# A change to a kernel

A Trainium2 kernel in Tile for eight cores. Each change is traced through the code before it is run; then its result is given, and at the end why.

## The inputs

From the reference program:

~~~python
D_MODEL = 1024
BATCH = 1
SEQ = 256
DEPTH = 2
N_MIXERS = 2
EPS = 1e-6
NSA_HEADS = 16
NSA_KV_GROUPS = 4
NSA_HEAD_DIM = 64
NSA_Q_DIM = NSA_HEADS * NSA_HEAD_DIM
NSA_KV_DIM = NSA_KV_GROUPS * NSA_HEAD_DIM
NSA_IN_COLS = NSA_Q_DIM + 6 * NSA_KV_DIM + 3 * NSA_HEADS
CMP_BLOCK = 32
CMP_STRIDE = 16
CMP_HIDDEN = 256
SEL_BLOCK = 64
SEL_TOP_N = 16
WINDOW = 512
Q_BLOCK = 128
SEL_Q_CHUNK = 16
REL_BUCKETS = 32
REL_MAX_DIST = 128
SSD_EXPAND = 2
SSD_D_INNER = SSD_EXPAND * D_MODEL
SSD_HEAD_DIM = 64
SSD_HEADS = SSD_D_INNER // SSD_HEAD_DIM
SSD_GROUPS = 8
SSD_STATE = 128
SSD_CONV = 4
SSD_CHUNK = 128
SSD_CONV_DIM = SSD_D_INNER + 2 * SSD_GROUPS * SSD_STATE
SSD_IN_COLS = SSD_D_INNER + SSD_CONV_DIM + SSD_HEADS
DT_MIN = 1e-3
DT_MAX = 1e-1
MLP_HIDDEN = 4 * D_MODEL
N_NSA_LAYERS = (DEPTH + 1) // 2
N_SSD_LAYERS = DEPTH // 2
kernel_name = 'nsa_mamba2_interleaved_trunk'
~~~

The reference program's inputs, by name, type and shape, before any split over the cores:

~~~text
x: bfloat16 [1, 256, 1024]
norm_mix_w: bfloat16 [2, 1024]
norm_mlp_w: bfloat16 [2, 1024]
rel_table: bfloat16 [32, 16]
nsa_w_in: bfloat16 [1, 1024, 2608]
nsa_q_gain: bfloat16 [1, 64]
nsa_k_gain: bfloat16 [1, 64]
cmp_pe_k: bfloat16 [1, 32, 64]
cmp_w1_k: bfloat16 [1, 32, 64, 256]
cmp_w2_k: bfloat16 [1, 256, 64]
cmp_pe_v: bfloat16 [1, 32, 64]
cmp_w1_v: bfloat16 [1, 32, 64, 256]
cmp_w2_v: bfloat16 [1, 256, 64]
nsa_w_out: bfloat16 [1, 1024, 1024]
ssd_w_in: bfloat16 [1, 1024, 6176]
ssd_conv_w: bfloat16 [1, 4, 4096]
ssd_conv_b: bfloat16 [1, 4096]
ssd_dt_bias: bfloat16 [1, 32]
ssd_a_log: bfloat16 [1, 32]
ssd_d: bfloat16 [1, 32]
ssd_norm_w: bfloat16 [1, 2048]
ssd_w_out: bfloat16 [1, 2048, 1024]
mlp_w_up: bfloat16 [2, 1024, 4096]
mlp_w_down: bfloat16 [2, 4096, 1024]
~~~

## The kernel

This version passes the check below.

~~~python
import math
import ml_dtypes
import numpy as np
import concourse.bass as bass
from concourse import mybir
ALL = ("core_a", "core_b", "hbm")
BF = mybir.dt.bfloat16
F32 = mybir.dt.float32
FR = mybir.dt.float32r
ACT = mybir.ActivationFunctionType
OP = mybir.AluOpType
AX = mybir.AxisListType
ENG = mybir.EngineType
GROUPS = [list(range(8))]
EPS = 1e-6
NEG = -1e30
def input_shard_spec():
    return {
        "nsa_w_out": (None, None, ALL),
        "ssd_w_out": (None, None, ALL),
        "mlp_w_up": (None, None, ALL),
        "mlp_w_down": (None, None, ALL),
    }
def _bucket(dist):
    d = np.maximum(dist, 0)
    df = np.maximum(d, 1).astype(np.float32)
    large = 16 + (np.log(df / np.float32(16)) / np.float32(math.log(8.0)) * np.float32(16)).astype(np.int32)
    large = np.minimum(large, 31)
    return np.where(d < 16, d, large)
C_ID, C_M31, C_NID, C_U, C_ONE, C_U2, C_L, C_END = 0, 128, 130, 258, 386, 514, 642, 770
def _consts():
    c = np.zeros((128, C_END), np.float32)
    i = np.arange(128)
    c[:, C_ID:C_ID + 128] = np.eye(128)
    c[:, C_NID:C_NID + 128] = -np.eye(128)
    u = (i[:, None] <= i[None, :]).astype(np.float32)
    c[:, C_U:C_U + 128] = u
    c[:, C_ONE:C_ONE + 128] = 1.0
    c[:, C_U2:C_U2 + 128] = u
    c[:, C_L:C_L + 128] = (i[:, None] > i[None, :])
    c[:, C_M31] = (i >= 31)
    c[:, C_M31 + 1] = 1.0
    return c.astype(ml_dtypes.bfloat16)
def _onehot():
    c = np.zeros((33, 512), np.float32)
    dist = 255 - np.arange(512)
    bk = np.where(dist >= 0, _bucket(dist), 32)
    c[bk, np.arange(512)] = 1.0
    return c.astype(ml_dtypes.bfloat16)
def kernel(tc, ins, outs):
    nc = tc.nc
    with tc.sbuf_pool(name="sb", bufs=1) as sb, tc.psum_pool(name="ps", bufs=8) as psp:
        with tc.manual_schedule(engines={ENG.PE, ENG.Activation, ENG.DVE, ENG.SP}):
            rx = {}
            for n, w in (("o", 128), ("x1", 128), ("h10", 256), ("h11", 256), ("x2", 128), ("y", 256), ("x3", 128),
                         ("h30", 256), ("h31", 256), ("x4", 128)):
                for a in range(2):
                    rx[n, a] = sb.tile([128, 8, w], BF, name=f"rx_{n}{a}", tag=f"rx_{n}{a}")
            with tc.collective(replica_groups=GROUPS, shared_outs=[t[:] for t in rx.values()], sems=len(rx)) as cc:
                _body(tc, nc, ins, outs[0], sb, psp, cc, rx)
def _body(tc, nc, ins, out, sb, psp, cc, rcv):
    V, S, G, PE, DQ = nc.vector, nc.scalar, nc.gpsimd, nc.tensor, nc.sync
    H = range(2)
    def T(name, shape, dt=BF, tag=None):
        return sb.tile(shape, dt, name=name, tag=tag or name)
    def bank(dt=F32):
        return psp.tile([128, 512 if dt == F32 else 1024], dt, name="bk", tag="bk")
    def mm(o, l, r, st, sp):
        PE.matmul(o, lhsT=l, rhs=r, start=st, stop=sp)
    def coll(dst, src, **kw):
        recv = sems.pop(0)
        n = cc.remote_dma_broadcast_einops(dst, src, remote_sem=recv, **kw)
        cc.wait_inc(recv, n, acquire=[dst])
    def ag(dst, src):
        coll(dst, src, repeat="R p f -> S p R f")
    sems = list(cc.sems)
    S.preload_act_table_set("natural_log_exp_and_others")
    pid = DQ.partition_id()
    gidx = pid // 2
    pidg = G.partition_id()
    cst = nc.inline_tensor(_consts(), name="kconst")
    ohc = nc.inline_tensor(_onehot(), name="kbucket")
    cb = T("cb", [128, C_END])
    x_sb = T("x_sb", [128, 2, 1024])
    xr = ins["x"][0].rearrange("(a p) f -> p a f", p=128)
    nrm = T("nrm", [32, 128])
    S.dma_start(out=x_sb[:, 0], in_=xr[:, 0])
    S.dma_start(out=cb[:, 0:C_NID], in_=cst[:, 0:C_NID])
    S.dma_start(out=nrm[0:16, :], in_=ins["norm_mix_w"].rearrange("l (c d) -> (l c) d", d=128))
    S.dma_start(out=nrm[16:32, :], in_=ins["norm_mlp_w"].rearrange("l (c d) -> (l c) d", d=128))
    window = []
    small = []
    def later(o, i):
        small.append((o, i))
    def bulk(o, i):
        d = DQ.dma_start(out=o, in_=i)
        if len(window) >= 3:
            tc.add_manual_dep(d.ins, window[-3], mybir.DependencyInfo(
                mybir.DependencyClass.Sync, mybir.DependencyReason.DATA), reason="bulk load window")
        window.append(d.ins.name)
        if small:
            o, i = small.pop(0)
            DQ.dma_start(out=o, in_=i)
    w_in = T("w_in", [128, 8, 512])
    wi = ins["nsa_w_in"][0].rearrange("(c p) n -> p c n", p=128)
    DQ.dma_start(out=w_in[:, :, 0:128], in_=wi[:, :, bass.ds(pid * 128, 128)])
    tab = T("tab", [33, 2])
    G.memset(tab[32:33, :], NEG)
    DQ.dma_start(out=tab[0:32, :], in_=ins["rel_table"][:, bass.ds(pid * 2, 2)])
    oh = T("oh", [33, 512])
    DQ.dma_start(out=oh[:], in_=ohc[:, :])
    def load_kv(j, i, f=bulk):
        f(w_in[:, :, 128 + 64 * j:192 + 64 * j], wi[:, :, bass.ds(gidx * 64 + (1024 + 256 * i), 64)])
    load_kv(0, 2, DQ.dma_start)
    load_kv(1, 4, DQ.dma_start)
    DQ.dma_start(out=x_sb[:, 1], in_=xr[:, 1])
    load_kv(2, 0)
    load_kv(3, 1)
    DQ.dma_start(out=cb[:, C_NID:C_U], in_=cst[:, C_NID:C_U])
    w1 = T("w1", [128, 32, 256])
    for q in range(4):
        for j, n in enumerate(("cmp_w1_k", "cmp_w1_v")):
            bulk(w1[64 * j:64 * j + 64, 8 * q:8 * q + 8], ins[n][0, 8 * q:8 * q + 8].rearrange("l d e -> d l e"))
    w2 = T("w2", [128, 2, 2, 64])
    load_kv(4, 3)
    DQ.dma_start(out=w2[:, 0], in_=ins["cmp_w2_k"][0].rearrange("(a p) d -> p a d", p=128))
    DQ.dma_start(out=w2[:, 1], in_=ins["cmp_w2_v"][0].rearrange("(a p) d -> p a d", p=128))
    load_kv(5, 5)
    DQ.dma_start(out=cb[:, C_U:C_END], in_=cst[:, C_U:C_END])
    w_o = T("w_o", [128, 8, 128])
    wor = ins["nsa_w_out"][0].rearrange("(r p) n -> p r n", p=128)
    xo_sb = T("xo_sb", [128, 2, 128])
    def load_up(l, up):
        u = ins["mlp_w_up"][l].rearrange("(c p) n -> p c n", p=128)
        for q in range(4):
            bulk(up[:, 2 * q:2 * q + 2], u[:, 2 * q:2 * q + 2])
    def load_dn(l, dn):
        d = ins["mlp_w_down"][l].rearrange("(r p m) n -> p r m n", p=128, m=4)
        for q in range(4):
            bulk(dn[q // 2][:, 2 * (q % 2):2 * (q % 2) + 2], d[:, 2 * q:2 * q + 2])
    pg = T("pg", [34, 128])
    for i in H:
        src = ins["nsa_k_gain" if i else "nsa_q_gain"]
        G.dma_start(out=pg[32 + i:33 + i, :].rearrange("p (r d) -> p r d", r=2),
                    in_=src[0:1, :].unsqueeze(1).to_broadcast([1, 2, 64]))
    G.dma_start(out=pg[0:32, 0:64], in_=ins["cmp_pe_k"][0])
    G.dma_start(out=pg[0:32, 64:128], in_=ins["cmp_pe_v"][0])
    wg48 = T("wg48", [128, 8, 48])
    G.dma_start(out=wg48[:], in_=wi[:, :, 2560:2608])
    ident = cb[:, C_ID:C_ID + 128]
    nident = cb[:, C_NID:C_NID + 128]
    ones = cb[:, C_ONE:C_ONE + 128]
    onec = cb[:, C_ONE:C_ONE + 1]
    U = cb[:, C_U:C_U + 128]
    wrm = T("wrm", [128, 128])
    V.memset(wrm[:], 0.0)
    epst = T("epst", [128, 1], F32)
    V.memset(epst[:], EPS)
    def warm(n, w=512):
        b = bank()
        for _ in range(n):
            mm(b[:, 0:w].rearrange("p (n k) -> p n k", k=128), wrm[:],
               wrm[:].unsqueeze(1).to_broadcast([128, w // 128, 128]), True, True)
    qz = T("qz", [128, 2, 256], FR)
    kk = T("kk", [128, 2, 256], FR)
    kcT = T("kcT", [128, 128], FR)
    va = T("va", [128, 2, 2, 65])
    V.memset(qz[:].bitcast(F32), 0.0)
    V.memset(kcT[:].bitcast(F32), 0.0)
    V.memset(va[:, :, :, 64:65], 1.0)
    vca = T("vca", [16, 65])
    V.memset(vca[:, 64:65], 1.0)
    pre = T("pre", [128, 4, 260])
    V.memset(pre[:, :, 0:4], 0.0)
    warm(7)
    idf = T("idf", [128, 128], F32)
    xps = {}
    def xtrans(a):
        for q in H:
            b = xps[a, q] = bank(BF)
            for c in range(4):
                PE.transpose(b[:, c * 128:(c + 1) * 128], x_sb[:, a, (4 * q + c) * 128:(4 * q + c + 1) * 128], ident)
    xT = [[T(f"x{'hl'[q]}{a}", [128, 4, 128], FR) for q in H] for a in H]
    wfq = T("wfq", [128, 8, 256], FR)
    wfc = T("wfc", [128, 8, 128], FR)
    wfv = T("wfv", [128, 8, 134], FR)
    ssq = T("ssq", [128, 2], F32)
    ms = T("ms", [128, 2], F32)
    ems = T("ems", [128, 2], F32)
    lnm = T("lnm", [128, 2], F32)
    rx = T("rx", [128, 2], F32)
    nrx = T("nrx", [128, 2], F32)
    junk = T("junk", [128, 1024])
    def xevac(a, q, eng):
        o = xT[a][q][:].rearrange("p c t -> p (c t)")
        if eng is S:
            S.copy(o, xps[a, q][:, 0:512])
        else:
            V.tensor_copy(o, xps[a, q][:, 0:512])
    def fold_in(eng, o, lo, hi):
        eng.tensor_tensor(o, w_in[:, :, lo:hi], nw[:, 0:8].unsqueeze(2).to_broadcast([128, 8, hi - lo]), OP.mult)
    def xsq(a):
        S.activation(junk[:], x_sb[:, a, :], ACT.Square, accum_out=ssq[:, a:a + 1])
    def xstat(a):
        s = slice(a, a + 1)
        V.tensor_scalar(ms[:, s], ssq[:, s], 1.0 / 1024, EPS, OP.mult, OP.add)
        V.tensor_scalar(ems[:, s], ms[:, s], EPS, None, OP.mult)
        S.activation(lnm[:, s], ms[:, s], ACT.Ln)
        S.activation(rx[:, s], lnm[:, s], ACT.Exp, scale=-0.5)
        S.activation(nrx[:, s], rx[:, s], ACT.Copy, scale=-1.0)
    nw = T("nw", [128, 32], F32)
    peg = T("peg", [128, 34], F32)
    gq = T("gq", [128, 1], F32)
    gk = peg[:, 33:34]
    def norm_cols():
        b = bank(BF)
        PE.transpose(b[:, 0:32], nrm[:], ident[0:32, 0:32])
        V.tensor_copy(nw[:], b[:, 0:32])
    def gain_cols():
        b = bank(BF)
        PE.transpose(b[:, 0:34], pg[:], ident[0:34, 0:34])
        V.tensor_copy(peg[:], b[:, 0:34])
        V.tensor_scalar(gq[:], b[:, 32:33], 0.125, None, OP.mult)
    skew = nc.dram_tensor("skew", [2 * 128 * 512], BF)
    Tb = T("Tb", [128, 2, 400])
    tabb = T("tabb", [33, 2, 128])
    vrow = T("vrow", [128, 2, 512])
    def toeplitz():
        for h in H:
            b = bank()
            mm(b[:], tabb[:, h, :], oh[:], True, True)
            S.copy(vrow[:, h, :], b[:])
        G.dma_start(out=skew[:].rearrange("(h p i) -> p h i", h=2, p=128), in_=vrow[:])
    def toeplitz_read():
        for h in H:
            o = h * 128 * 512 + 127
            G.dma_start(out=Tb[:, h, :], in_=skew[o:o + 128 * 511].rearrange("(p i) -> p i", i=511)[:, 0:400])
    pbk, pbc, pbv = [None, None], [None, None], [None, None]
    qb = [bank(), bank()]
    def proj(o, a, w):
        for c in range(8):
            mm(o, xT[a][c // 4][:, c % 4], w(c), c == 0, c == 7)
    def proj_qk(a):
        proj(qb[a][:, 0:256], a, lambda c: wfq[:, c, :])
    def proj_c(a):
        pbc[a] = bank()
        proj(pbc[a][:, 0:128], a, lambda c: wfc[:, c, :])
    def proj_v(a):
        pbv[a] = bank()
        proj(pbv[a][:, 0:134], a, lambda c: wfv[:, c, :])
    def fold_g():
        G.tensor_tensor(wfv[:, :, 128:134].rearrange("p c (i h) -> p c i h", i=3),
                        wg48[:].rearrange("p c (i h) -> p c i h", i=3)[:, :, :, bass.ds(pidg * 2, 2)],
                        nw[:, 0:8].unsqueeze(2).unsqueeze(3).to_broadcast([128, 8, 3, 2]), OP.mult)
    sq = T("sq", [128, 2, 256], F32)
    s4 = T("s4", [128, 2, 4], F32)
    r4 = T("r4", [128, 2, 4], F32)
    qn = T("qn", [128, 2, 2, 64], F32)
    kn = T("kn", [128, 2, 2, 2, 64], F32)
    kcv = T("kcv", [128, 2, 128], F32)
    ge = T("ge", [128, 2, 6], F32)
    gate = T("gate", [128, 2, 6], F32)
    kcA = T("kcA", [128, 256])
    kcB = T("kcB", [128, 256])
    def norm_rows(a):
        ps = qb[a][:, 0:256]
        S.activation(sq[:, a], ps, ACT.Square)
        V.tensor_reduce(s4[:, a], sq[:, a].rearrange("p (g d) -> p g d", d=64), AX.X, OP.add)
        S.activation(r4[:, a], s4[:, a], ACT.Ln, scale=1.0 / 64, bias=ems[:, a:a + 1])
        S.activation(r4[:, a], r4[:, a], ACT.Exp, scale=-0.5)
        V.tensor_tensor(qn[:, a], ps[:, 0:128].rearrange("p (g d) -> p g d", d=64),
                        r4[:, a, 0:2].unsqueeze(2).to_broadcast([128, 2, 64]), OP.mult)
        for br in H:
            V.tensor_scalar(kn[:, a, br], ps[:, 128 + 64 * br:192 + 64 * br].unsqueeze(1).to_broadcast([128, 2, 64]),
                            r4[:, a, 2 + br:3 + br], None, OP.mult)
    def trans_q(a):
        ta = slice(a * 128, (a + 1) * 128)
        tb = bank()
        PE.transpose(tb[:, 0:128], qn[:, a].rearrange("p h d -> p (h d)"), idf[:])
        for h in H:
            hp = slice(64 * h, 64 * h + 64)
            S.activation(qz[hp, h, ta], tb[hp, 0:128], ACT.Copy, scale=gq[hp])
    def kc_rows(a):
        S.activation(kcv[:, a, :], pbc[a][:, 0:128], ACT.Copy, scale=rx[:, a:a + 1])
    def kc_cols(a):
        ta = slice(a * 128, (a + 1) * 128)
        tb = bank()
        PE.transpose(tb[:, 0:128], kcv[:, a, :], idf[:])
        t3 = tb[:, 0:128].rearrange("p (n l) -> p n l", l=16)
        V.tensor_tensor(kcA[:, ta].rearrange("p (n l) -> p n l", l=16), t3,
                        peg[:, 0:16].unsqueeze(1).to_broadcast([128, 8, 16]), OP.add)
        V.tensor_tensor(kcB[:, ta].rearrange("p (n l) -> p n l", l=16), t3,
                        peg[:, 16:32].unsqueeze(1).to_broadcast([128, 8, 16]), OP.add)
    def val_rows(a):
        S.activation(va[:, a, :, 0:64], pbv[a][:, 0:128].rearrange("p (b d) -> p b d", d=64), ACT.Copy,
                     scale=rx[:, a:a + 1])
    def key_cols(a):
        ta = slice(a * 128, (a + 1) * 128)
        tb = bank()
        PE.transpose(tb[:, 0:128], kn[:, a, 0].rearrange("p h d -> p (h d)"), idf[:])
        PE.transpose(tb[:, 128:256], kn[:, a, 1].rearrange("p h d -> p (h d)"), idf[:])
        V.tensor_scalar(kk[:, :, ta], tb[:, 0:256].rearrange("p (j t) -> p j t", t=128), gk, None, OP.mult)
    def gates(a):
        S.activation(ge[:, a, :], pbv[a][:, 128:134], ACT.Exp, scale=nrx[:, a:a + 1])
        V.tensor_scalar(ge[:, a, :], ge[:, a, :], 1.0, None, OP.add)
        V.reciprocal(gate[:, a, :], ge[:, a, :])
        if a == 0:
            V.tensor_scalar(gate[:, 0, 0:2], gate[:, 0, 0:2], cb[:, C_M31:C_M31 + 1], None, OP.mult)
    mx = T("mx", [128, 2, 2, 2], F32)
    mxb = T("mxb", [128, 2, 2, 2])
    mc = T("mc", [128, 2, 2])
    sS = {}
    def scores_mm(a):
        n = 128 * (a + 1)
        if a == 0:
            sS[0, 0] = bank()
        for h in H:
            b = sS[0, 0] if a == 0 else bank()
            o = (b[:, h * 256:(h + 1) * 256] if a == 0 else b[:]).rearrange("p (b k) -> p b k", b=2)
            sS[a, h, "v"] = o
            mm(o, qz[:, h, a * 128:(a + 1) * 128], kk[:, :, 0:n], True, False)
            mm(o, ident, Tb[:, h:h + 1, 128 - 128 * a:256].to_broadcast([128, 2, n]), False, True)
    def scores_max(a):
        if a == 0:
            V.tensor_reduce(mx[:, a].rearrange("p h b -> p (h b)"), sS[0, 0][:].rearrange("p (b k) -> p b k", b=4),
                            AX.X, OP.max)
        else:
            for h in H:
                V.tensor_reduce(mx[:, a, h, :], sS[a, h, "v"], AX.X, OP.max)
        V.tensor_copy(mxb[:, a], mx[:, a])
    sT = {}
    def scoresT(a):
        ta = slice(a * 128, (a + 1) * 128)
        for kb in range(a + 1):
            b = sT[a, kb] = bank()
            o4 = b[:].rearrange("p (h b t) -> p h b t", h=2, b=2)
            for br in H:
                mm(o4[:, :, br, :], kk[:, br, kb * 128:(kb + 1) * 128], qz[:, :, ta], br == 0, False)
            off = 128 - 128 * a + 128 * kb
            for h in H:
                mm(o4[:, h], Tb[:, h, off:off + 128], ident.unsqueeze(1).to_broadcast([128, 2, 128]), False, False)
    pt = {}
    def expT(a):
        for kb in range(a + 1):
            b = sT[a, kb]
            for h in H:
                for br in H:
                    j = h * 2 + br
                    mm(b[:, j * 128:(j + 1) * 128], mxb[:, a, h, br:br + 1].to_broadcast([128, 128]), nident,
                       False, j == 3)
            p = pt[a, kb] = T(f"pt{a}{kb}", [128, 4, 128])
            S.activation(p[:].rearrange("p j t -> p (j t)"), b[:], ACT.Exp)
    hs = T("hs", [128, 2, 2, 16], F32)
    hid = T("hid", [128, 2, 2, 16])
    def compress():
        hb = [bank(), bank()]
        for e in H:
            for l in range(32):
                for j in H:
                    pj = slice(64 * j, 64 * j + 64)
                    src = kcA if l < 16 else kcB
                    rhs = src[pj, :].rearrange("p (n l) -> p n l", l=16)[:, (l // 16):(l // 16) + 15, l % 16]
                    mm(hb[j][:, e * 16:e * 16 + 15], w1[pj, l, e * 128:(e + 1) * 128], rhs, l == 0, l == 31)
        return hb
    def compress_out(hb):
        hv = [hb[j][:, 0:32].rearrange("p (e n) -> p e n", e=2)[:, :, 0:15] for j in H]
        for j in H:
            S.activation(hs[:, j, :, 0:15], hv[j], ACT.Exp, scale=-1.0)
        sv = hs[:, :, :, 0:15]
        S.activation(sv, sv, ACT.Ln, bias=1.0)
        S.activation(sv, sv, ACT.Exp, scale=-1.0)
        for j in H:
            V.tensor_tensor(hid[:, j, :, 0:15], hs[:, j, :, 0:15], hv[j], OP.mult)
    def compress_w2():
        b = bank()
        for j in H:
            for e in H:
                mm(b[0:15, 64 * j:64 * j + 64], hid[:, j, e, 0:15], w2[:, j, e, :], e == 0, e == 1)
        return b
    kcn = T("kcn", [16, 2, 64], F32)
    css = T("css", [16, 1], F32)
    cs2 = T("cs2", [16, 64], F32)
    def cmp_norm(b):
        S.activation(cs2[0:15], b[0:15, 0:64], ACT.Square, accum_out=css[0:15])
        S.activation(css[0:15], css[0:15], ACT.Ln, scale=1.0 / 64, bias=epst[0:15, 0:1])
        S.activation(css[0:15], css[0:15], ACT.Exp, scale=-0.5)
        V.tensor_copy(vca[0:15, 0:64], b[0:15, 64:128])
        V.tensor_scalar(kcn[0:15], b[0:15, 0:64].unsqueeze(1).to_broadcast([15, 2, 64]), css[0:15], None, OP.mult)
    def cmp_cols():
        t = bank()
        PE.transpose(t[:, 0:15], kcn[0:15].rearrange("p a d -> p (a d)"), idf[0:15, 0:15])
        V.tensor_scalar(kcT[:, 0:15], t[:, 0:15], gk, None, OP.mult)
    def cols(h, a):
        return Tb[:, h, 144 - 128 * a:400 - 128 * a].rearrange("p (n l) -> p n l", l=16)[:, :, 15]
    ptc = T("ptc", [16, 2, 2, 128])
    def cmp_scores():
        b2 = bank()
        for a in H:
            for h in H:
                o = b2[:, (a * 2 + h) * 16:(a * 2 + h) * 16 + 16]
                mm(o, qz[:, h, a * 128:(a + 1) * 128], kcT[:, 0:16], True, False)
                mm(o, ident, cols(h, a), False, True)
        V.tensor_reduce(mc[:].rearrange("p a h -> p (a h)"),
                        b2[:, 0:64].rearrange("p (j n) -> p j n", j=4)[:, :, 0:15], AX.X, OP.max)
        bc = bank()
        o4 = bc[:].rearrange("p (a h t) -> p a h t", a=2, h=2)
        for a in H:
            mm(o4[:, a], kcT[:], qz[:, :, a * 128:(a + 1) * 128], a == 0, False)
            for h in H:
                mm(o4[0:15, a, h], cols(h, a)[:, 0:15], ident, False, False)
        for a in H:
            for h in H:
                mm(o4[:, a, h], mc[:, a, h:h + 1].to_broadcast([128, 128]), nident, False, a == 1 and h == 1)
        S.activation(ptc[0:15].rearrange("p a h t -> p (a h t)"), bc[0:15, :], ACT.Exp)
    ot = [T(f"ot{a}", [128, 128]) for a in H]
    tmp = T("otmp", [128, 2, 3, 2, 64])
    rd = T("rd", [128, 2, 6], F32)
    obk = {}
    def pv(a):
        ob = obk[a] = bank()
        for h in H:
            for br in H:
                o = ob[:, ((1 + br) * 2 + h) * 65:((1 + br) * 2 + h + 1) * 65]
                for kb in range(a + 1):
                    mm(o, pt[a, kb][:, h * 2 + br, :], va[:, kb, br, :], kb == 0, kb == a)
    obc = {}
    def pvc(a):
        ob = obc[a] = bank()
        for h in H:
            mm(ob[:, h * 65:(h + 1) * 65], ptc[0:15, a, h, :], vca[0:15, :], True, True)
    tbk = {}
    def attn_pre(a):
        o3 = obk[a][:, 130:390].rearrange("p (j d) -> p j d", d=65)
        V.reciprocal(rd[:, a, 2:6].unsqueeze(2), o3[:, :, 64:65])
        V.tensor_tensor(rd[:, a, 2:6], rd[:, a, 2:6], gate[:, a, 2:6], OP.mult)
        V.tensor_tensor(tmp[:, a, 1:3].rearrange("p b h d -> p (b h) d"), o3[:, :, 0:64],
                        rd[:, a, 2:6].unsqueeze(2).to_broadcast([128, 4, 64]), OP.mult)
        t = tbk[a] = bank()
        for br in (1, 2):
            mm(t[:, 0:128], tmp[:, a, br].rearrange("p h d -> p (h d)"), ident, br == 1, False)
    def attn_out(a):
        o3 = obc[a][:, 0:130].rearrange("p (j d) -> p j d", d=65)
        V.reciprocal(rd[:, a, 0:2].unsqueeze(2), o3[:, :, 64:65])
        for h in H:
            V.tensor_scalar(tmp[:, a, 0, h], o3[:, h, 0:64], rd[:, a, h:h + 1], gate[:, a, h:h + 1], OP.mult, OP.mult)
        t = tbk[a]
        mm(t[:, 0:128], tmp[:, a, 0].rearrange("p h d -> p (h d)"), ident, False, True)
        V.tensor_copy(ot[a][:], t[:, 0:128])
        ag(rcv["o", a][:], ot[a][:])
    x_own = T("x_own0", [128, 256], F32)
    def own_slice():
        b = bank(BF)
        for a in H:
            PE.transpose(b[:, a * 128:(a + 1) * 128], xo_sb[:, a, :], ident)
        S.copy(x_own[:], b[:, 0:256])
    cwt = T("cwt", [128, 4, 8], F32)
    dg = T("dg", [128, 4, 4, 128], tag="x_sb")
    drow2 = T("drow2", [1, 4, 64])
    dcol = T("dcol", [128, 2], F32)
    aneg = T("aneg", [128, 4], F32)
    def ssd_consts():
        b = bank(BF)
        for i in range(4):
            PE.transpose(b[:, i * 8:i * 8 + 8], crow[:, i * 128:(i + 1) * 128], ident[0:8, 0:8])
        V.tensor_copy(cwt[:].rearrange("p a b -> p (a b)"), b[:, 0:32])
        for i in range(4):
            G.tensor_tensor(dg[:, i], ident.unsqueeze(1).to_broadcast([128, 4, 128]),
                            cwt[:, i, 0:4].unsqueeze(2).to_broadcast([128, 4, 128]), OP.mult)
        V.tensor_copy(drow2[:], drow[:].unsqueeze(2).to_broadcast([1, 4, 64]))
        b = bank()
        for i in H:
            mm(b[:, i:i + 1], drow2[:, 2 * i:2 * i + 2, :].rearrange("p a d -> p (a d)"), onec[0:1], True, True)
        V.tensor_copy(dcol[:], b[:, 0:2])
        S.activation(aneg[:], hrow[:, 1, :], ACT.Exp)
        V.tensor_scalar(aneg[:], aneg[:], -1.0, None, OP.mult)
    V.tensor_copy(idf[:], ident)
    xsq(0)
    xtrans(0)
    norm_cols()
    xevac(0, 0, V)
    xevac(0, 1, S)
    xstat(0)
    V.tensor_copy(tabb[:], tab[:].unsqueeze(2).to_broadcast([33, 2, 128]))
    warm(5)
    fold_in(V, wfq[:, :, 0:128], 0, 128)
    toeplitz()
    xtrans(1)
    xsq(1)
    fold_in(V, wfq[:, :, 128:256], 128, 256)
    xevac(1, 0, V)
    proj_qk(0)
    xevac(1, 1, S)
    xstat(1)
    fold_in(G, wfc[:], 256, 384)
    toeplitz_read()
    fold_g()
    proj_qk(1)
    norm_rows(0)
    gain_cols()
    warm(3)
    norm_rows(1)
    trans_q(0)
    key_cols(0)
    proj_c(0)
    trans_q(1)
    key_cols(1)
    scores_mm(0)
    proj_c(1)
    kc_rows(0)
    kc_rows(1)
    scores_max(0)
    scores_mm(1)
    kc_cols(0)
    kc_cols(1)
    scoresT(0)
    scores_max(1)
    expT(0)
    scoresT(1)
    hb = compress()
    fold_in(V, wfv[:, :, 0:128], 384, 512)
    compress_out(hb)
    expT(1)
    proj_v(0)
    cbk = compress_w2()
    proj_v(1)
    cmp_norm(cbk)
    val_rows(0)
    val_rows(1)
    cmp_cols()
    pv(0)
    pv(1)
    warm(3)
    gates(0)
    gates(1)
    cmp_scores()
    attn_pre(0)
    attn_pre(1)
    up, dn = [None, None], [None, None]
    crow = T("crow", [8, 512])
    brow = T("brow", [128, 512])
    G.memset(brow[:], 0.0)
    G.memset(crow[:], 0.0)
    cw, cbias = ins["ssd_conv_w"][0], ins["ssd_conv_b"]
    for (o, n, off) in ((0, 256, pid * 256), (256, 128, pid * 128 + 2048), (384, 128, pid * 128 + 3072)):
        later(crow[0:4, o:o + n], cw[:, bass.ds(off, n)])
        later(brow[0:1, o:o + n], cbias[:, bass.ds(off, n)])
    later(crow[4:5, 0:256], ins["ssd_norm_w"][:, bass.ds(pid * 256, 256)])
    drow = T("drow", [1, 4])
    later(drow[:], ins["ssd_d"][:, bass.ds(pid * 4, 4)])
    hrow = T("hrow", [128, 2, 4])
    later(hrow[:, 0, :], ins["ssd_dt_bias"][:, bass.ds(pid * 4, 4)].to_broadcast([128, 4]))
    later(hrow[:, 1, :], ins["ssd_a_log"][:, bass.ds(pid * 4, 4)].to_broadcast([128, 4]))
    later(xo_sb[:], xr[:, :, bass.ds(pid * 128, 128)])
    up[0] = T("up0", [128, 8, 512], tag="wfq")
    dn0a = T("dn0a", [128, 4, 4, 128], tag="wfc")
    dn0b = T("dn0b", [128, 2144], tag="wfv")
    dn0 = [dn0a[:], dn0b[:, 0:2048].rearrange("p (r m n) -> p r m n", r=4, m=4)]
    dn[0] = lambda r: dn0[r // 4][:, r % 4]
    load_up(0, up[0])
    for q in H:
        bulk(w_o[:, 4 * q:4 * q + 4], wor[:, 4 * q:4 * q + 4])
    load_dn(0, dn0)
    w_s = T("w_s", [128, 8, 516])
    w_z = T("w_z", [128, 8, 256])
    ws = ins["ssd_w_in"][0].rearrange("(c p) n -> p c n", p=128)
    bulk(w_s[:, :, 512:516], ws[:, :, bass.ds(pid * 4 + 6144, 4)])
    for o, n, off in ((0, 256, pid * 256 + 2048), (256, 128, pid * 128 + 4096), (384, 128, pid * 128 + 5120)):
        for q in H:
            bulk(w_s[:, 4 * q:4 * q + 4, o:o + n], ws[:, 4 * q:4 * q + 4, bass.ds(off, n)])
    w_so = T("w_so", [128, 16, 128])
    wsr = ins["ssd_w_out"][0].rearrange("(r p) n -> p r n", p=128)
    for a in H:
        pvc(a)
    ssd_consts()
    own_slice()
    attn_out(0)
    warm(2)
    attn_out(1)
    warm(1)
    up1dn1 = T("up1dn1", [128, 8192], tag="w1")
    up[1] = up1dn1[:, 0:4096].rearrange("p (c n) -> p c n", c=8)
    dn1 = up1dn1[:, 4096:8192].rearrange("p (r m n) -> p r m n", r=8, m=4)
    def fold(w, col, cs, act=None):
        for c in cs:
            if c % 2 if act is None else act:
                S.activation(w[:, c, :], w[:, c, :], ACT.Copy, scale=nw[:, col + c:col + c + 1])
            else:
                V.tensor_scalar(w[:, c, :], w[:, c, :], nw[:, col + c:col + c + 1], None, OP.mult)
    gate_ins = {}
    xf = {}
    xg = {}
    def residual(n, a, add0, add1):
        xb = T(f"xb{n}{a}", [128, 128])
        gate_ins[n, a] = V.tensor_tensor(xb[:], add0, add1, OP.add).ins.name
        g = xg[n, a] = rcv[f"x{n}", a]
        ag(g[:], xb[:])
        xf[n, a] = T(f"xf{n}{a}", [128, 128], F32)
        V.tensor_tensor(xf[n, a][:], add0, add1, OP.add)
    def out_proj(n, a, w, src, k, prev):
        b = bank()
        for r in range(k):
            mm(b[:, 0:128], w[:, r, :], src(r), r == 0, r == k - 1)
        residual(n, a, b[:, 0:128], prev)
    sqs = {}
    def squares(n, a, act):
        s = sqs[n, a] = T(f"sq{n}{a}", [128, 8, 128], tag=f"xl{a}")
        g = xg[n, a]
        k = 8 if act else 4
        S.activation(s[:, 0:k], g[:, 0:k], ACT.Square)
        if k < 8:
            V.tensor_tensor(s[:, k:8], g[:, k:8], g[:, k:8], OP.mult)
    hT = {}
    r2 = {}
    def up_mm(l, n, a, j):
        g = xg[n, a]
        b = bank()
        for i in range(2):
            m = 2 * j + i
            for c in range(8):
                mm(b[:, i * 128:(i + 1) * 128], up[l][:, c].rearrange("p (q m) -> p m q", m=4)[:, m], g[:, c, :],
                   c == 0, c == 7)
        h = T(f"hT{n}{a}{j}", [128, 256], tag=f"hT{a}{j}")
        rl = T(f"rl{n}{a}{j}", [128, 256], F32, tag=f"rl{a}{j}")
        S.activation(rl[:], b[:, 0:256], ACT.Relu)
        V.tensor_tensor(h[:], rl[:], rl[:], OP.mult)
        ag(rcv[f"h{n}{j}", a][:], h[:])
    def mlp_stats(n, a, last):
        s = sqs[n, a]
        b = bank()
        if last:
            for c in range(8):
                mm(b[:, 0:1], s[:, c, :], onec, c == 0, c == 7)
            w = 1
        else:
            for c in range(8):
                mm(b[:, 0:128], ones, s[:, c, :], c == 0, c == 7)
            w = 128
        l = T(f"ml{n}{a}", [128, w], F32)
        S.activation(l[:], b[:, 0:w], ACT.Ln, scale=1.0 / 1024, bias=epst[:, 0:1])
        r2[n, a] = T(f"r2{n}{a}", [128, w], F32)
        S.activation(r2[n, a][:], l[:], ACT.Exp, scale=-1.0)
    db = {}
    def down(l, n, a, j):
        if j == 0:
            db[n, a] = bank()
        o = db[n, a][:, 0:128]
        for r in range(8):
            for i in range(2):
                h = rcv[f"h{n}{j}", a][:, r, i * 128:(i + 1) * 128]
                w = dn[l](r)[:, 2 * j + i, :]
                first, last = j == 0 and r == 0 and i == 0, j == 1 and r == 7 and i == 1
                if l == 0:
                    mm(o, w, h, first, last)
                else:
                    mm(o, h, w, first, last)
    def mlp_out(n, a):
        t = T(f"ms{n}{a}", [128, 128], F32)
        V.tensor_tensor(t[:], db[n, a][:, 0:128], r2[n, a][:], OP.mult)
        residual(n + 1, a, t[:], xf[n, a][:])
    fold(up[0], 16, range(8))
    for a in H:
        out_proj(1, a, w_o, lambda r, a=a: rcv["o", a][:, r, :], 8, x_own[:, a * 128:(a + 1) * 128])
    warm(2)
    squares(1, 0, True)
    up_mm(0, 1, 0, 0)
    up_mm(0, 1, 0, 1)
    squares(1, 1, True)
    up_mm(0, 1, 1, 0)
    up_mm(0, 1, 1, 1)
    mlp_stats(1, 0, False)
    mlp_stats(1, 1, False)
    fold(w_s, 8, range(8))
    down(0, 1, 0, 0)
    down(0, 1, 0, 1)
    mlp_out(1, 0)
    down(0, 1, 1, 0)
    down(0, 1, 1, 1)
    squares(2, 0, False)
    mlp_out(1, 1)
    dn[1] = lambda r: dn1[:, r]
    window[-3:] = [gate_ins[2, 1]] * 3
    for q in H:
        bulk(w_z[:, 4 * q:4 * q + 4], ws[:, 4 * q:4 * q + 4, bass.ds(pid * 256, 256)])
    load_up(1, up[1])
    for q in range(4):
        bulk(w_so[:, 4 * q:4 * q + 4], wsr[:, 4 * q:4 * q + 4])
    load_dn(1, [dn1[:, 0:4], dn1[:, 4:8]])
    st = {}
    def stat_mm(a):
        s = sqs[2, a]
        b = st["sb", a] = bank()
        for c in range(8):
            mm(b[:, 0:128], ones, s[:, c, :], c == 0, c == 7)
        for c in range(8):
            mm(b[:, 128:129], s[:, c, :], onec, c == 0, c == 7)
    def stat_ln(a):
        l = st["sl", a] = T(f"sl{a}", [128, 129], F32)
        S.activation(l[:], st["sb", a][:, 0:129], ACT.Ln, scale=1.0 / 1024, bias=epst[:, 0:1])
    def stat_exp(a):
        R = st["R", a] = T(f"R{a}", [128, 129], F32)
        S.activation(R[:], st["sl", a][:], ACT.Exp, scale=-0.5)
    def ssd_dt(a):
        g = xg[2, a]
        b = st["db", a] = bank()
        for c in range(8):
            mm(b[:, 0:4], g[:, c, :], w_s[:, c, 512:516], c == 0, c == 7)
    def softplus_in(a):
        b, R = st["db", a], st["R", a]
        dtu = st["dtu", a] = T(f"dtu{a}", [128, 4], F32)
        V.scalar_tensor_tensor(dtu[:], b[:, 0:4], R[:, 128:129], hrow[:, 0, :], OP.mult, OP.add)
        dta = st["dta", a] = T(f"dta{a}", [128, 4], F32)
        S.activation(dta[:], dtu[:], ACT.Abs)
        S.activation(dta[:], dta[:], ACT.Exp, scale=-1.0)
        S.activation(dta[:], dta[:], ACT.Ln, bias=1.0)
    def softplus(a):
        dtu, dta = st["dtu", a], st["dta", a]
        dt = st["dt", a] = T(f"dt{a}", [128, 4], F32)
        V.scalar_tensor_tensor(dt[:], dtu[:], 0.0, dta[:], OP.max, OP.add)
        av = st["av", a] = T(f"av{a}", [128, 4])
        V.tensor_tensor(av[:], dt[:], aneg[:], OP.mult)
        La = st["La", a] = T(f"La{a}", [128, 4, 128])
        G.tensor_tensor(La[:], cb[:, C_L:C_L + 128].unsqueeze(1).to_broadcast([128, 4, 128]),
                        av[:].unsqueeze(2).to_broadcast([128, 4, 128]), OP.mult)
    def ssd_proj(a, key, m0):
        g = xg[2, a]
        b = st[key, a] = bank()
        for i in range(2):
            m = m0 + i
            for c in range(8):
                w = w_z[:, c, i * 128:(i + 1) * 128] if key == "Z" else w_s[:, c, m * 128:(m + 1) * 128]
                mm(b[:, i * 128:(i + 1) * 128], w, g[:, c, :], c == 0, c == 7)
    def Rb(a, n):
        return st["R", a][:, 0:128].unsqueeze(1).to_broadcast([128, n, 128])
    def pre_evac(a, key, m0):
        V.tensor_tensor(pre[:, m0:m0 + 2, 4 + a * 128:132 + a * 128],
                        st[key, a][:, 0:256].rearrange("p (m t) -> p m t", m=2), Rb(a, 2), OP.mult)
    def conv(a, key, m0):
        b = st["c" + key, a] = bank()
        for i in range(2):
            m = m0 + i
            o = b[:, i * 128:(i + 1) * 128]
            for k in range(4):
                mm(o, dg[:, m, k, :], pre[:, m, 1 + k + a * 128:129 + k + a * 128], k == 0, False)
            mm(o, brow[:, m * 128:(m + 1) * 128], ones, False, True)
    xbc = T("xbc", [128, 4, 256], tag="xh0")
    E01 = T("E01", [128, 2, 4, 128], tag="xh1")
    M01 = T("M01", [128, 2, 4, 128], tag="junk")
    def silu1(a, key):
        e = st["s" + key, a] = T(f"s{key}{a}", [128, 256], F32)
        src = st["u", a] if key == "Z" else st["c" + key, a]
        S.activation(e[:], src[:, 0:256], ACT.Exp, scale=-1.0)
    def silu2(a, key):
        e = st["s" + key, a]
        S.activation(e[:], e[:], ACT.Ln, bias=1.0)
    def silu3(a, key):
        e = st["s" + key, a]
        S.activation(e[:], e[:], ACT.Exp, scale=-1.0)
    def silu4(a, key, m0):
        V.tensor_tensor(xbc[:, m0:m0 + 2, a * 128:(a + 1) * 128], st["s" + key, a][:].rearrange("p (m t) -> p m t", m=2),
                        st["c" + key, a][:, 0:256].rearrange("p (m t) -> p m t", m=2), OP.mult)
    def z_evac(a):
        u = st["u", a] = T(f"u{a}", [128, 256], F32)
        V.tensor_tensor(u[:].rearrange("p (m t) -> p m t", m=2), st["Z", a][:, 0:256].rearrange("p (m t) -> p m t", m=2),
                        Rb(a, 2), OP.mult)
    def xt(a):
        b = bank(BF)
        for i in H:
            PE.transpose(b[:, i * 128:(i + 1) * 128], xbc[:, i, a * 128:(a + 1) * 128], ident)
        X = st["X", a] = T(f"X{a}", [128, 4, 64])
        V.tensor_tensor(X[:], b[:, 0:256].rearrange("p (h d) -> p h d", h=4),
                        st["dt", a][:].unsqueeze(2).to_broadcast([128, 4, 64]), OP.mult)
    def cbt(a):
        b = bank()
        ta = slice(a * 128, (a + 1) * 128)
        c = st["cbm", a] = T(f"cbm{a}", [128, (a + 1) * 128])
        mm(b[:, 0:128], xbc[:, 2, ta], xbc[:, 3, ta], True, True)
        if a:
            mm(b[:, 128:256], xbc[:, 2, 0:128], xbc[:, 3, ta], True, True)
        V.tensor_tensor(c[:], b[:, 0:128 * (a + 1)], cb[:, C_U:C_U + 128 * (a + 1)], OP.mult)
    def decay_mm(a):
        b = st["eb", a] = bank()
        for h in range(4):
            mm(b[:, h * 128:(h + 1) * 128], st["La", a][:, h, :], U, True, True)
        if a:
            b = st["eb", 2] = bank()
            for h in range(4):
                o = b[:, h * 128:(h + 1) * 128]
                mm(o, st["La", 0][:, h, :], ones, True, False)
                mm(o, st["av", 1][:, h:h + 1].to_broadcast([128, 128]), U, False, True)
    E2 = T("E2", [128, 4, 128])
    M2 = T("M2", [128, 4, 128])
    def decay_exp(k):
        E = st["E", k] = E01[:, k] if k < 2 else E2[:]
        S.activation(E.rearrange("p h t -> p (h t)"), st["eb", k][:], ACT.Exp)
    def decay_mask(a):
        V.tensor_tensor(M01[:, a], st["E", a], st["cbm", a][:, 0:128].unsqueeze(1).to_broadcast([128, 4, 128]), OP.mult)
        if a:
            V.tensor_tensor(M2[:], st["E", 2], st["cbm", 1][:, 128:256].unsqueeze(1).to_broadcast([128, 4, 128]),
                            OP.mult)
    def ymm(a):
        b = bank()
        for h in range(4):
            pp = slice(64 * (h % 2), 64 * (h % 2) + 64)
            o = b[pp, (h // 2) * 128:(h // 2 + 1) * 128]
            mm(o, st["X", a][:, h, :], M01[:, a, h, :], True, a == 0)
            if a:
                mm(o, st["X", 0][:, h, :], M2[:, h, :], False, True)
        st["yb", a] = b
    def yout1a(a):
        b = st["yb", a]
        y = st["y", a] = T(f"y{a}", [128, 256], F32)
        for i in H:
            V.scalar_tensor_tensor(y[:, i * 128:(i + 1) * 128], xbc[:, i, a * 128:(a + 1) * 128], dcol[:, i:i + 1],
                                   b[:, i * 128:(i + 1) * 128], OP.mult, OP.add)
    def yout1b(a):
        y = st["y", a]
        V.tensor_tensor(y[:], y[:], st["u", a][:], OP.mult)
    def yout2(a):
        y = st["y", a]
        V.tensor_tensor(y[:], y[:], st["sZ", a][:], OP.mult)
    def ynorm1(a):
        s = T(f"ysq{a}", [128, 256])
        S.activation(s[:], st["y", a][:], ACT.Square)
        b = st["nb", a] = bank()
        for i in H:
            mm(b[:, 0:128], ones, s[:, i * 128:(i + 1) * 128], i == 0, i == 1)
    def ynorm2(a):
        y = st["y", a]
        ry = T(f"ry{a}", [128, 128], F32)
        S.activation(ry[:], st["nb", a][:, 0:128], ACT.Ln, scale=1.0 / 256, bias=epst[:, 0:1])
        S.activation(ry[:], ry[:], ACT.Exp, scale=-0.5)
        yn = T(f"yn{a}", [128, 256])
        for i in H:
            V.scalar_tensor_tensor(yn[:, i * 128:(i + 1) * 128], y[:, i * 128:(i + 1) * 128], cwt[:, i, 4:5], ry[:],
                                   OP.mult, OP.mult)
        ag(rcv["y", a][:], yn[:])
    def wso(a):
        out_proj(3, a, w_so, lambda r: rcv["y", a][:, r // 2, (r % 2) * 128:(r % 2 + 1) * 128], 16, xf[2, a][:])
    BC, X, Z = ("BC", 2), ("X", 0), ("Z", 4)
    ssd_dt(0)
    stat_mm(0)
    stat_ln(0)
    stat_exp(0)
    ssd_proj(0, *BC)
    ssd_proj(0, *X)
    softplus_in(0)
    pre_evac(0, *BC)
    conv(0, *BC)
    squares(2, 1, False)
    ssd_dt(1)
    pre_evac(0, *X)
    softplus(0)
    stat_mm(1)
    conv(0, *X)
    silu1(0, "BC")
    silu2(0, "BC")
    stat_ln(1)
    silu3(0, "BC")
    fold(w_z, 8, range(8), False)
    stat_exp(1)
    silu4(0, *BC)
    silu1(0, "X")
    ssd_proj(1, *BC)
    silu2(0, "X")
    softplus_in(1)
    pre_evac(1, *BC)
    silu3(0, "X")
    cbt(0)
    decay_mm(0)
    decay_exp(0)
    silu4(0, *X)
    ssd_proj(1, *X)
    xt(0)
    conv(1, *BC)
    pre_evac(1, *X)
    decay_mask(0)
    softplus(1)
    conv(1, *X)
    ymm(0)
    silu1(1, "BC")
    silu2(1, "BC")
    silu1(1, "X")
    silu3(1, "BC")
    silu2(1, "X")
    yout1a(0)
    silu4(1, *BC)
    silu3(1, "X")
    ssd_proj(0, *Z)
    ssd_proj(1, *Z)
    z_evac(0)
    silu1(0, "Z")
    silu4(1, *X)
    silu2(0, "Z")
    cbt(1)
    decay_mm(1)
    z_evac(1)
    xt(1)
    decay_exp(1)
    silu3(0, "Z")
    decay_exp(2)
    silu1(1, "Z")
    yout1b(0)
    silu2(1, "Z")
    decay_mask(1)
    silu3(1, "Z")
    yout2(0)
    ymm(1)
    ynorm1(0)
    yout1a(1)
    warm(4)
    yout1b(1)
    ynorm2(0)
    yout2(1)
    ynorm1(1)
    ynorm2(1)
    fold(up[1], 24, (4, 5, 6, 7), False)
    fold(up[1], 24, (0, 1, 2, 3), True)
    wso(0)
    warm(4)
    wso(1)
    squares(3, 0, True)
    up_mm(1, 3, 0, 0)
    up_mm(1, 3, 0, 1)
    squares(3, 1, True)
    up_mm(1, 3, 1, 0)
    up_mm(1, 3, 1, 1)
    mlp_stats(3, 0, True)
    mlp_stats(3, 1, True)
    xt3 = T("xt3", [128, 256], F32)
    b = bank()
    for a in H:
        PE.transpose(b[:, a * 128:(a + 1) * 128], xf[3, a][:], idf[:])
    S.copy(xt3[:], b[:, 0:256])
    def finish(a):
        ob = T(f"ob{a}", [128, 128])
        V.scalar_tensor_tensor(ob[:], db[3, a][:, 0:128], r2[3, a][:], xt3[:, a * 128:(a + 1) * 128], OP.mult, OP.add)
        ag(rcv["x4", a][:], ob[:])
        DQ.dma_start(out=out[0, a * 128:(a + 1) * 128, :], in_=rcv["x4", a][:].rearrange("p r d -> p (r d)"))
    for a in H:
        down(1, 3, a, 0)
        down(1, 3, a, 1)
        finish(a)
~~~

## The check

Each version is built for the chip and then run in the instruction-level simulator with its race detector on. The run must end, and the outputs must be finite and agree with the reference within bounds. A version can fail by a data race, a semaphore race, a deadlock, NaN or inf, wrong values, a read of memory that it has not written, or a refusal by the build. The simulator fills memory that was never written with NaN and refuses most reads of bytes that still belong to an earlier tile. Tile gives a tile its slot at its first write; tiles of one tag take their slots in the order in which the code first writes them, while other ready work may be reordered; a deadlock over slots is found when the kernel is built. The race detector takes semaphore waits and drains, with what follows from them, as order. Queue order serves between TensorE's matmuls and transposes, except in the row-tile case below; on another engine it does not order a compute instruction's write after an earlier compute instruction's read, whatever the distance. It also counts as data races, when nothing orders them, two engines on one PSUM bank and 32-partition quadrant, reads included; two matmuls from different row tiles of one tiling mode into one bank and quadrant; and two Pool instructions in which different Q7 cores both read or both write the same 16 partitions, the cores being counted from each operand's start partition. A wait on an engine's compute instruction covers its earlier compute instructions. Most reads of SBUF or PSUM bytes last written under another tensor's name are refused, padding included.

## Change 1, to the kernel above

~~~diff
--- before.py
+++ after.py
@@ -490,12 +490,12 @@
     xevac(1, 0, V)
     proj_qk(0)
     xevac(1, 1, S)
-    xstat(1)
     fold_in(G, wfc[:], 256, 384)
     toeplitz_read()
     fold_g()
     proj_qk(1)
     norm_rows(0)
+    xstat(1)
     gain_cols()
     warm(3)
     norm_rows(1)
@@ -515,8 +515,8 @@
     scoresT(0)
     scores_max(1)
     expT(0)
+    hb = compress()
     scoresT(1)
-    hb = compress()
     fold_in(V, wfv[:, :, 0:128], 384, 512)
     compress_out(hb)
     expT(1)
@@ -527,9 +527,9 @@
     val_rows(0)
     val_rows(1)
     cmp_cols()
+    own_slice()
     pv(0)
     pv(1)
-    warm(3)
     gates(0)
     gates(1)
     cmp_scores()
@@ -540,6 +540,7 @@
     brow = T("brow", [128, 512])
     G.memset(brow[:], 0.0)
     G.memset(crow[:], 0.0)
+    later(xo_sb[:], xr[:, :, bass.ds(pid * 128, 128)])
     cw, cbias = ins["ssd_conv_w"][0], ins["ssd_conv_b"]
     for (o, n, off) in ((0, 256, pid * 256), (256, 128, pid * 128 + 2048), (384, 128, pid * 128 + 3072)):
         later(crow[0:4, o:o + n], cw[:, bass.ds(off, n)])
@@ -550,7 +551,6 @@
     hrow = T("hrow", [128, 2, 4])
     later(hrow[:, 0, :], ins["ssd_dt_bias"][:, bass.ds(pid * 4, 4)].to_broadcast([128, 4]))
     later(hrow[:, 1, :], ins["ssd_a_log"][:, bass.ds(pid * 4, 4)].to_broadcast([128, 4]))
-    later(xo_sb[:], xr[:, :, bass.ds(pid * 128, 128)])
     up[0] = T("up0", [128, 8, 512], tag="wfq")
     dn0a = T("dn0a", [128, 4, 4, 128], tag="wfc")
     dn0b = T("dn0b", [128, 2144], tag="wfv")
@@ -564,19 +564,21 @@
     w_z = T("w_z", [128, 8, 256])
     ws = ins["ssd_w_in"][0].rearrange("(c p) n -> p c n", p=128)
     bulk(w_s[:, :, 512:516], ws[:, :, bass.ds(pid * 4 + 6144, 4)])
-    for o, n, off in ((0, 256, pid * 256 + 2048), (256, 128, pid * 128 + 4096), (384, 128, pid * 128 + 5120)):
+    def load_ws(o, n, off):
         for q in H:
             bulk(w_s[:, 4 * q:4 * q + 4, o:o + n], ws[:, 4 * q:4 * q + 4, bass.ds(off, n)])
+    load_ws(256, 128, pid * 128 + 4096)
+    load_ws(384, 128, pid * 128 + 5120)
     w_so = T("w_so", [128, 16, 128])
     wsr = ins["ssd_w_out"][0].rearrange("(r p) n -> p r n", p=128)
     for a in H:
         pvc(a)
-    ssd_consts()
-    own_slice()
+    warm(2)
     attn_out(0)
     warm(2)
     attn_out(1)
-    warm(1)
+    warm(2)
+    ssd_consts()
     up1dn1 = T("up1dn1", [128, 8192], tag="w1")
     up[1] = up1dn1[:, 0:4096].rearrange("p (c n) -> p c n", c=8)
     dn1 = up1dn1[:, 4096:8192].rearrange("p (r m n) -> p r m n", r=8, m=4)
@@ -660,7 +662,9 @@
     fold(up[0], 16, range(8))
     for a in H:
         out_proj(1, a, w_o, lambda r, a=a: rcv["o", a][:, r, :], 8, x_own[:, a * 128:(a + 1) * 128])
-    warm(2)
+        warm(2)
+    window[-3:] = [gate_ins[1, 1]] * 3
+    load_ws(0, 256, pid * 256 + 2048)
     squares(1, 0, True)
     up_mm(0, 1, 0, 0)
     up_mm(0, 1, 0, 1)
@@ -886,32 +890,33 @@
     silu4(1, *BC)
     silu3(1, "X")
     ssd_proj(0, *Z)
-    ssd_proj(1, *Z)
+    cbt(1)
+    decay_mm(1)
     z_evac(0)
     silu1(0, "Z")
     silu4(1, *X)
     silu2(0, "Z")
-    cbt(1)
-    decay_mm(1)
-    z_evac(1)
+    decay_exp(1)
     xt(1)
-    decay_exp(1)
     silu3(0, "Z")
     decay_exp(2)
+    ssd_proj(1, *Z)
+    decay_mask(1)
+    yout1b(0)
+    z_evac(1)
+    yout2(0)
     silu1(1, "Z")
-    yout1b(0)
-    silu2(1, "Z")
-    decay_mask(1)
-    silu3(1, "Z")
-    yout2(0)
     ymm(1)
     ynorm1(0)
+    silu2(1, "Z")
     yout1a(1)
+    warm(2)
+    silu3(1, "Z")
+    yout1b(1)
+    yout2(1)
+    ynorm2(0)
+    ynorm1(1)
     warm(4)
-    yout1b(1)
-    ynorm2(0)
-    yout2(1)
-    ynorm1(1)
     ynorm2(1)
     fold(up[1], 24, (4, 5, 6, 7), False)
     fold(up[1], 24, (0, 1, 2, 3), True)
@@ -933,10 +938,18 @@
     S.copy(xt3[:], b[:, 0:256])
     def finish(a):
         ob = T(f"ob{a}", [128, 128])
-        V.scalar_tensor_tensor(ob[:], db[3, a][:, 0:128], r2[3, a][:], xt3[:, a * 128:(a + 1) * 128], OP.mult, OP.add)
+        ob_ins[a] = V.scalar_tensor_tensor(ob[:], db[3, a][:, 0:128], r2[3, a][:], xt3[:, a * 128:(a + 1) * 128],
+                                           OP.mult, OP.add).ins.name
         ag(rcv["x4", a][:], ob[:])
-        DQ.dma_start(out=out[0, a * 128:(a + 1) * 128, :], in_=rcv["x4", a][:].rearrange("p r d -> p (r d)"))
+    def store(a):
+        d = DQ.dma_start(out=out[0, a * 128:(a + 1) * 128, :], in_=rcv["x4", a][:].rearrange("p r d -> p (r d)"))
+        if a == 0:
+            tc.add_manual_dep(d.ins, ob_ins[1], mybir.DependencyInfo(
+                mybir.DependencyClass.Sync, mybir.DependencyReason.DATA), reason="behind the last gather")
+    ob_ins = {}
     for a in H:
         down(1, 3, a, 0)
         down(1, 3, a, 1)
         finish(a)
+    for a in H:
+        store(a)
~~~

### Trace

1. The hunks in order.
 - `xstat(1)` moves behind `norm_rows(0)`; touches column 1 of `ms`, `ems`, `lnm`, `rx`, `nrx`.
 - `hb = compress()` moves ahead of `scoresT(1)`; two PSUM slots of tag `bk` against two others.
 - `own_slice()` moves up behind `cmp_cols()`, and a `warm(3)` goes; reads `xo_sb`, writes `x_own`, one bank.
 - `later(xo_sb[:], ...)` moves to the head of its list.
 - `load_ws` replaces the `w_s` loop; columns 256:512 load there, columns 0:256 later.
 - `ssd_consts()` moves behind `attn_out(1)`; `warm` counts change.
 - `warm(2)` enters the `out_proj` loop; `window[-3:]` is set to `gate_ins[1, 1]`, then `load_ws(0, 256, ...)`.
 - The Z part of the SSD layer is reordered; Z, `cbt`, `decay` and `y` banks.
 - `finish` is split from `store`, with a manual dependency on `ob_ins[1]`.

2. `xstat(1)`. Its input is `ssq[:, 1:2]`, written by `xsq(1)`, which still stands earlier. Between the old and new place stand folds, `toeplitz_read()`, `proj_qk(1)` and `norm_rows(0)`. Does any of these read column 1? `norm_rows(0)` takes `bias=ems[:, a:a + 1]` with a = 0, and `xstat(0)` wrote that. The first reader of column 1 is `norm_rows(1)`, two calls after the new place; `rx[:, 1:2]` is first read in `kc_rows(1)`. The order of writer and reader stands.

3. `compress()` before `scoresT(1)`. It reads `kcA`, `kcB` and `w1`; `kc_cols(0)` and `kc_cols(1)` still precede it. It opens two banks, `hb[0]` and `hb[1]`; `scoresT(1)` then opens `sT[1, 0]` and `sT[1, 1]`. Could the eight slots of `psp` lock? The earlier banks of `scores_mm` end at `scores_max(1)`, and that of `scoresT(0)` ends at `expT(0)`, all issued before. After those four the next `bank()` is in `proj_v(0)`, behind `compress_out(hb)` and `expT(1)`. Four live banks out of eight leave room, and each release depends only on instructions written earlier.

4. `own_slice()`. Its lines:
 `PE.transpose(b[:, a * 128:(a + 1) * 128], xo_sb[:, a, :], ident)` for a = 0, 1, then `S.copy(x_own[:], b[:, 0:256])`.
 Who has written `xo_sb` by then? The tile is made by `xo_sb = T("xo_sb", [128, 2, 128])`, which only names it. The one line that supplies a writer is `later(xo_sb[:], xr[:, :, bass.ds(pid * 128, 128)])`.

5. The place of that writer. `later` does `small.append((o, i))` and issues nothing. The DMA is issued in `bulk`: `if small: o, i = small.pop(0)` and `DQ.dma_start(out=o, in_=i)`. In the new text the sequence is: `cmp_cols()`, `own_slice()`, `pv(0)`, `pv(1)`, `gates(0)`, `gates(1)`, `cmp_scores()`, `attn_pre(0)`, `attn_pre(1)`, the two `G.memset` calls, then `later(xo_sb...)`, then the rest of the list, then `load_up(0, up[0])`. The first `bulk` of `load_up` (q = 0) pops entry 0, which is now the `xo_sb` load.

6. Could an earlier `bulk` call have popped it? The earlier calls are `load_kv(2, 0)`, `load_kv(3, 1)`, eight for `w1`, `load_kv(4, 3)` and `load_kv(5, 5)`. At each of them `small` is empty, since every `later` line stands after `attn_pre(1)`. So no. Could the tile share bytes filled under its name some other way? Its tag is its own name, and no other `T` call uses it, so no earlier tile of that tag exists.

7. Does Tile order the read behind the later load? Dependencies come from the access history as instructions are traced: when the transposes are traced, the history of `xo_sb` holds no write, so there is no read-after-write edge. The later DMA is a write after a read, so it is ordered behind the transposes. Moving the load to the head of the list makes it early among the small loads, but not earlier than the read. For a = 0 and a = 1 alike, the transposes read bytes that no instruction has written, on all eight cores. Moreover the tile takes its slot at its first write, which has not come. In the old text `own_slice()` stood behind all the `bulk` calls: 4 for `up`, 2 for `w_o`, 4 for `dn`, 5 for `w_s`, 15 pops for 11 entries, with `xo_sb` as the eleventh.

8. What the bytes would do: even if the read were let through, unwritten memory holds NaN; `x_own` feeds `out_proj(1, a, ...)` as `prev`, and hence the residual. The refusal of the unwritten read comes first.

9. `load_ws`. Bulk calls in the stretch fall to 4 + 2 + 4 + 1 + 4 = 15 less none: columns 256:384 and 384:512 take two each, and columns 0:256 two more later. The old total was 1 + 6 = 7 for `w_s`, so step 7's old count is 17, and the new one is 15. Eleven entries are still all popped before `ssd_consts()`. The last two `bulk` calls come after `residual(1, 1, ...)` sets `gate_ins[1, 1]`, and `fold(w_s, 8, range(8))` comes later still, so all columns are written before they are read.

10. `ssd_consts()` writes `dg` under tag `x_sb` and `cwt`, `dcol`, `aneg`. First readers are `conv`, `yout1a` and `softplus`, far later. `x_sb` is last read by `xtrans(1)` and `xsq(1)`.

11. The Z part. `cbt(1)` reads `xbc` rows 2 and 3, written by `silu4(1, *BC)` before it. `xt(1)` follows `silu4(1, *X)`. `decay_mask(1)` follows `decay_exp(1)`, `decay_exp(2)` and `cbt(1)`. `yout2(0)` follows `silu3(0, "Z")`; `yout2(1)` follows `silu3(1, "Z")`. `z_evac(1)` follows `ssd_proj(1, *Z)`. Every key is set before it is read.

12. `store`. `ob_ins` is bound before the loop that calls `finish`; `store(0)` runs after `finish(1)`, so `ob_ins[1]` exists. The DVE instruction it names does not depend on the store, so there is no cycle.

13. Weighing. Only one fault stands: the transposes in `own_slice()` precede the sole load of `xo_sb`, on every schedule, since the load is a write after their read and is ordered behind them. It is met during attention, before any output. The forecast is a read of memory that was never written.

Verdict before the run: it reads memory that it has not written, or goes out of bounds (chance of passing: 3 in 100).

### Result

The version produced NaN or inf.

~~~text
concourse.bass_interp.WorkerFailure: Worker process crashed during simulation: 1 (exit code 1), 2 (exit code 1), 3 (exit code 1), 4 (exit code 1), 5 (exit code 1), 6 (exit code 1), 7 (exit code 1), 8 (exit code 1)
Worker 1 raised bass_rust.NonfiniteError: bk_610 has 32768 nan elements, 100%
(The other workers' errors are in this exception's `raised`, and on stderr.)
~~~

## Trying a fix

Steps 4 to 7 found this fault. Only worker 1's message is printed: 32768 elements of bk_610, all NaN, equal 128 by 256, what S.copy in own_slice() reads. The repair needs xo_sb loaded before that call; a direct DMA at its tile line keeps own_slice() early.

~~~diff
--- before.py
+++ after.py
@@ -131,4 +131,5 @@
     wor = ins["nsa_w_out"][0].rearrange("(r p) n -> p r n", p=128)
     xo_sb = T("xo_sb", [128, 2, 128])
+    DQ.dma_start(out=xo_sb[:], in_=xr[:, :, bass.ds(pid * 128, 128)])
     def load_up(l, up):
         u = ins["mlp_w_up"][l].rearrange("(c p) n -> p c n", p=128)
@@ -541,5 +542,4 @@
     G.memset(brow[:], 0.0)
     G.memset(crow[:], 0.0)
-    later(xo_sb[:], xr[:, :, bass.ds(pid * 128, 128)])
     cw, cbias = ins["ssd_conv_w"][0], ins["ssd_conv_b"]
     for (o, n, off) in ((0, 256, pid * 256), (256, 128, pid * 128 + 2048), (384, 128, pid * 128 + 3072)):
~~~

The load is now traced before the transposes, so Tile makes them wait for it, and both halves of xo_sb are written. The tile has its own tag, so no slot is contested and no space is added. Ten small entries remain for 15 pops before ssd_consts(). The remaining risk is a fault hidden by the NaN, in the reordered Z part, the split w_s load or store; a recount of their banks and dependencies finds none. Chance of passing: 91 in 100.

The patched version passed the check.

The run confirms that a load of `xo_sb` written before `own_slice()` ends the NaN; no chip ran it. This cures the fault and keeps `own_slice()` early. It gives up the load's place at the head of `small`; like the entries of `small`, the direct DMA is not entered in `window`. "15 pops" in the forecast is false: 15 `bulk` calls find ten entries, so ten pop. No other hunk was tested alone.

## Why change 1 failed

The code shows that `later` only queues, and Tile makes a read wait only for writes already traced. In the first kernel the call of `own_slice()` behind the `bulk` call that issues this load protected the transposes. The direct DMA gives them that write again.

A chip is harmed too (not run): the failing code would put whatever SBUF held into `x_own`, which `out_proj(1, ...)` adds to the residual.

The trace in hindsight. Steps 4 to 7 decided the case and their cause was right; the form of the failure was not.
Step 8 is false in "The refusal of the unwritten read comes first": nothing refused the read, and the run ended in NaN. The final step's forecast of an unwritten read carries the same error, though step 8 itself noted the NaN fill.
Step 7 is false in "5 for `w_s`, 15 pops": the old code makes 1 + 6 = 7 calls there, so 17 `bulk` calls for 11 entries; step 9 corrects the count of calls.
Step 2 miscounts in "two calls after the new place": `gain_cols()` and `warm(3)` stand between, so `norm_rows(1)` is the third call after it; the order it concludes still holds.
Step 10 is inexact on first readers: `ssd_consts()` itself already reads `cwt` for `dg` and `aneg` for its sign change, both after their writes.
The result shows that the build accepts such a read. The patched version keeps the other hunks and passes, which supports the trace in closing them, together and not one by one.

To carry over. When a consumer is moved earlier past loads queued by a helper such as `later`, find the call that actually issues the load and check that it is still written before the first read.
